# A change to a kernel

A Trainium2 kernel in raw Bass. Each change is traced through the code before it is run; then its result is given, and at the end why.

## The inputs

From the reference program:

~~~python
D_MODEL = 2048
BATCH = 1
SEQ = 256
DEPTH = 1
MEM_LEN = 256
MLA_HEADS = 8
MLA_NOPE_DIM = 128
MLA_ROPE_DIM = 64
MLA_QK_DIM = MLA_NOPE_DIM + MLA_ROPE_DIM
MLA_V_DIM = 128
MLA_Q_RANK = 512
MLA_KV_RANK = 256
SB_HEADS = 8
SB_HEAD_DIM = 128
MLA_OUT = MLA_HEADS * MLA_V_DIM
SB_OUT = SB_HEADS * SB_HEAD_DIM
D_MIX = MLA_OUT + SB_OUT
IN_SPLITS = (MLA_Q_RANK,
             MLA_Q_RANK + MLA_KV_RANK,
             MLA_Q_RANK + MLA_KV_RANK + MLA_ROPE_DIM,
             MLA_Q_RANK + MLA_KV_RANK + MLA_ROPE_DIM + SB_OUT,
             MLA_Q_RANK + MLA_KV_RANK + MLA_ROPE_DIM + 2 * SB_OUT)
IN_COLS = MLA_Q_RANK + MLA_KV_RANK + MLA_ROPE_DIM + 3 * SB_OUT
MEM_HEADS = 4
MEM_HEAD_DIM = 128
N_GROUPS = 4
EXPERTS_PER_GROUP = 8
N_EXPERTS = N_GROUPS * EXPERTS_PER_GROUP
TOP_K = 2
D_EXPERT = 512
Q_BLOCK = 128
ROPE_THETA = 10000.0
EPS = 1e-6
kernel_name = "hymba_mla_stickbreaking_hiermoe_block"
~~~

The reference program's inputs, by name, type and shape:

~~~text
x: float32 [1, 256, 2048]
mem: float32 [1, 256, 2048]
positions: int32 [1, 256]
norm_mix: float32 [1, 2048]
w_in: float32 [1, 2048, 3904]
norm_q_lat: float32 [1, 512]
w_q_b: float32 [1, 512, 1536]
norm_kv_lat: float32 [1, 256]
w_kv_b: float32 [1, 256, 2048]
norm_mla_out: float32 [1, 1024]
norm_sb_out: float32 [1, 1024]
w_out: float32 [1, 2048, 2048]
norm_mem_x: float32 [1, 2048]
norm_mem_src: float32 [1, 2048]
w_mem_q: float32 [1, 2048, 512]
w_mem_kv: float32 [1, 2048, 1024]
w_mem_o: float32 [1, 512, 2048]
norm_ffn: float32 [1, 2048]
w_group: float32 [1, 2048, 4]
b_group: float32 [1, 4]
w_expert_router: float32 [1, 2048, 32]
b_expert: float32 [1, 32]
w_gate: float32 [1, 32, 2048, 512]
w_up: float32 [1, 32, 2048, 512]
w_down: float32 [1, 32, 512, 2048]
norm_final: float32 [2048]
~~~

## The kernel

This version passes the check below. Parts that the changes do not touch are left out, as marked.

~~~python
from contextlib import ExitStack
import concourse.bass as bass
from concourse import mybir
F32 = mybir.dt.float32
F32R = mybir.dt.float32r
I32 = mybir.dt.int32
U32 = mybir.dt.uint32
ALU = mybir.AluOpType
ACT = mybir.ActivationFunctionType
AX = mybir.AxisListType.X
P = 128
SEQ, D = 256, 2048
TT = SEQ // P
KD = D // P
Q_RANK, KV_RANK, ROPE = 512, 256, 64
HEADS, HD = 8, 128
MEM_HEADS = 4
GROUPS, PER_GROUP = 4, 8
EXPERTS = GROUPS * PER_GROUP
FE = 512
# ... lines 21 to 26 stand in the diff
PASS_ROWS = EXPERTS * SLOTS
EPS = 1e-6
# ... lines 29 to 31 left out
RING = 4
BY_GAIN = 3
LAST_BANKS = [[0, 1, 2, 3], [5, 6, 4, 7]]
X_PARTS = 4
OUT_IN_HEAD = {4: (0,), 5: (1,), 6: (2,), 7: (3, 4)}
MIX_TURNS = [(2,), (3, 4), (5,), (6,), (7,), (), (), ()]
UK = 2
UN = 512
Q_LAT, KV_LAT, SB_Q, SB_K, SB_V, Q_PE, Q_NOPE, K_NOPE, V_MLA = 0, 1, 2, 4, 6, 8, 9, 11, 13
MEM_K, MEM_V, W_OUT, MEM_Q, MEM_O, CHUNKS = 15, 16, 17, 25, 26, 30
def chunk_tiles(c):
    if Q_PE <= c < K_NOPE:
        return Q_RANK // P
    if K_NOPE <= c < MEM_K:
        return KV_RANK // P
    if W_OUT <= c < MEM_Q:
        return HEADS
    return MEM_HEADS if c >= MEM_O else KD
def chunk_cols(c):
    return KV_RANK + ROPE if c == KV_LAT else UN
UNITS = []
# ... lines 53 to 57 left out
POS = {unit: n for n, unit in enumerate(UNITS)}
START = [POS[(c, 0)] for c in range(CHUNKS)]
# ... lines 60 to 65 stand in the diff
STANDING = [Q_NOPE, Q_NOPE + 1, K_NOPE, K_NOPE + 1]
BY_VECTOR = list(range(W_OUT, MEM_Q)) + list(range(MEM_O, CHUNKS))
# ... lines 68 to 73 left out
SPLIT_K = dict(SPLITS)
# ... lines 75 to 81 left out
def layer(nc, x, mem, positions, norm_mix, w_in, norm_q_lat, w_q_b, norm_kv_lat, w_kv_b,
# ... lines 83 to 87 left out
    def S(name):
        if name not in sems:
            sems[name] = ctx.enter_context(nc.semaphore(name))
        return sems[name]
    with ctx:
        base = nc.sbuf_base + (-nc.sbuf_base) % 64
        at = [base]
        limit = nc.sbuf_usable_end
        def place(name, shape, dt=F32, offset=None):
            size = 4
            for s in shape[1:]:
                size *= s
            if offset is None:
                offset = at[0]
                at[0] += size + (-size) % 64
            assert offset + size <= limit, (name, offset + size, limit)
            return nc.alloc_sbuf_tensor_at(name, shape, dt, offset=offset)
        x_res = place("x_res", [P, TT, D])
        a_hi_at = at[0]
        a_hi = place("a_hi", [P, KD, SEQ], F32R)
# ... lines 108 to 111 left out
        w_hi = place("w_hi", [P, RING, UK, UN], F32R)
        w_lo = place("w_lo", [P, RING, UK, UN], F32R)
        nat = place("nat", [P, 2, TT, UN])
# ... lines 115 to 125 left out
        before = sb_mask[:, 0:P]
# ... lines 127 to 130 left out
        sums = place("sums", [P, 16])
        rstd = place("rstd", [P, 16])
        rope_cs = place("rope_cs", [P, 2, TT, ROPE // 2])
        small = place("small", [P, 64])
        hot_0 = place("hot_0", [P, TT, SLOTS])
        minus_half = place("minus_half", [P, TT])
# ... lines 137 to 143 stand in the diff
        qsb_t = place("qsb_t", [P, HEADS, SEQ])
        ksb_t = place("ksb_t", [P, HEADS, SEQ])
# ... lines 146 to 159 left out
        mem_junk = place("mem_junk", [P, D], offset=km_at)
        mem_sb = place("mem_sb", [P, TT, D], offset=o_at)
# ... lines 162 to 167 left out
        down = place("down", [P, NJ, D], offset=a_hi_at)
        at[0] = max(at[0], e_at + 5 * 16 * 1024)
# ... lines 170 to 185 left out
        memo_lo = place("memo_lo", [P, MEM_HEADS, SEQ], F32R, offset=w_at + 52 * 1024)
# ... lines 187 to 189 left out
        junk2 = place("junk2", [P, UN], offset=sb_mask_at + 512)
# ... lines 191 to 195 left out
        both = place("both", [P, 36], offset=end_at + 7616)
        xe = place("xe", [P, KD, SLOTS], offset=end_at)
        xe_raw = place("xe_raw", [P, KD, SLOTS], offset=end_at + 2048)
        y_sb = place("y_sb", [P, UN], offset=end_at + 4096)
# ... lines 200 to 202 left out
        comb_t = place("comb_t", [P, TT, P], offset=mla_mask_at)
        act_t = place("act_t", [P, P], offset=mla_mask_at + 1024)
# ... lines 205 to 214 left out
        ps = [ctx.enter_context(nc.psum_tensor(f"ps{i}", [P, 512], F32)) for i in range(8)]
# ... lines 216 to 243 left out
        def chunk_out(c):
            if c in BY_VECTOR:
                return S("chunk_added"), BY_VECTOR.index(c) + 1
            return S("chunk_copied"), sum(1 for d in range(c + 1) if d not in BY_VECTOR)
# ... lines 248 to 278 left out
        SS_MEM, SS_X, SS_Q, SS_KV, SS_A, SS_B, SS_X1, SS_X2, = range(0, 16, 2)
        block = ctx.enter_context(nc.Block())
        @block.sync
        def _(sp):
# ... lines 283 to 420 left out
            for part, (b, q0, q1) in enumerate(((0, 0, 8), (1, 0, 4), (1, 4, 8))):
                sp.wait_ge(S(f"gu_used{b}"), total_2)
                for m, w in enumerate((w_gate, w_up)):
                    rows = w[0, EXPERTS - 1].rearrange("(p k) f -> p (k f)", k=KD)
                    k0 = b * KD // 2
                    sp.dma_start(gu[1][:, m, k0 + q0:k0 + q1, :].rearrange("p k f -> p (k f)"),
                                 rows[:, (k0 + q0) * FE:(k0 + q1) * FE]).then_inc(
                                     S(f"last_loaded{part}"), 16)
            sp.wait_ge(S("down_used"), total_1)
            for half in range(2):
                cols = slice(half * D // 2, (half + 1) * D // 2)
# ... lines 432 to 438 stand in the diff
            for g, (made, need) in ((0, ("final_scaled", 1)), (2, ("final", 1)),
                                    (1, ("final_scaled", 2)), (3, ("final", 2))):
                sp.wait_ge(S(made), need)
                cols = slice(g * UN, (g + 1) * UN)
                sp.dma_start(out[0, 0:P, cols], x_sum[:, 0, cols]).then_inc(S("stored"), 16)
            for half, (scaled, direct) in enumerate(((BY_GAIN, 3), (BY_GAIN, 5))):
                sp.wait_ge(S("final_scaled"), scaled)
                sp.wait_ge(S("final"), direct)
                cols = slice(half * D // 2, (half + 1) * D // 2)
                sp.dma_start(out[0, P:2 * P, cols], x_sum[:, 1, cols]).then_inc(S("stored"), 16)
            sp.wait_ge(S("stored"), 16 * 6)
        @block.tensor
        def _(pe):
            def split_turn(name, src, k_from=0, k_to=None):
                k0, kn = SPLIT0[name], SPLIT_K[name]
# ... lines 454 to 582 left out
            for n, (c, i) in enumerate(LATENT):
                hi, lo = (cq_hi, cq_lo) if c < K_NOPE else (ckv_hi, ckv_lo)
                if c in STANDING:
                    project_standing(c, i, hi, lo)
                else:
# ... lines 588 to 594 stand in the diff
                if h == 0:
                    pe.wait_ge(*chunk_out(V_MLA + 1))
# ... lines 597 to 692 left out
            pe.wait_ge(*chunk_out(MEM_Q - 1))
            split_turn("memx", x_res, KD - 4, KD)
            project_units(MEM_Q, [3], 0, a2_hi, a2_lo)
            def project_tile(c, i, t, hi, lo):
                kn = chunk_tiles(c)
                u = POS[(c, i)]
                acc = ps[acc_bank(c) + t]
                pe.wait_ge(S("w_rounded"), u + 1)
                pe.wait_ge(S("w_split"), u + 1)
                for j in range(UK):
                    k = i * UK + j
                    xh, xl = hi[:, k, t * P:(t + 1) * P], lo[:, k, t * P:(t + 1) * P]
                    wh, wl = w_hi[:, u % RING, j, :], w_lo[:, u % RING, j, :]
                    pe.matmul(acc[:, :], xh, wh, start=(k == 0), stop=False)
                    pe.matmul(acc[:, :], xh, wl, start=False, stop=False)
                    mm = pe.matmul(acc[:, :], xl, wh, start=False, stop=(k == kn - 1))
# ... lines 709 to 714 stand in the diff
                    mm = pe.transpose(ps[5 + t][:, f * P:(f + 1) * P],
                                      nat[:, 1, t, f * P:(f + 1) * P], ident[:, :])
# ... lines 717 to 763 left out
            project_tile(MEM_O, 1, 0, a_hi, memo_lo).then_inc(S("tile_made"), 1)
# ... lines 765 to 769 left out
            project_tile(MEM_O + 1, 1, 0, a_hi, memo_lo).then_inc(S("tile_made"), 1)
            pe.wait_ge(S("memo_lo"), 2)
# ... lines 772 to 774 left out
            def router_turn(q):
                pe.wait_ge(*chunk_out(MEM_O + q))
                for b in range(2):
                    if q >= 1:
                        pe.wait_ge(S("h_copied"), 4 * q - 2 + 2 * b)
                    for i in range(2):
                        for t in range(TT):
                            k = 4 * q + 2 * b + i
                            mm = pe.transpose(ps[4 + b][:, i * SEQ + t * P:i * SEQ + (t + 1) * P],
                                              x_res[:, t, k * P:(k + 1) * P], ident[:, :])
# ... lines 785 to 792 stand in the diff
                mm.then_inc(S("last_turned"), 1)
            def router_logits(q, tiles=range(TT)):
                for t in tiles:
                    for i in range(4):
                        k = 4 * q + i
                        mm = pe.matmul(ps[6 + t][k % 2 * 64:k % 2 * 64 + 64, 0:P], w_r[:, k, :],
                                       h_t[:, q % 2, i, t * P:(t + 1) * P],
                                       start=(k < 2), stop=(k >= KD - 6))
                mm.then_inc(S("logits"), 1)
# ... lines 802 to 806 left out
            project_units(MEM_O + 2, [1], lo=memo_lo)
            pe.wait_ge(S("h_copied"), 4)
# ... lines 809 to 824 stand in the diff
                pe.matmul(ps[2 + t][:, 0:36], parts[:, t * P:(t + 1) * P], both[:, :], start=True, stop=False)
                pe.wait_ge(S("last_copied"), t + 1)
# ... lines 827 to 832 left out
            pe.wait_ge(S("first_chosen"), 1)
# ... lines 834 to 851 stand in the diff
                pe.matmul(ps[2][:, 0:TT * EXPERTS], before, sel, start=True, stop=False)
# ... lines 853 to 857 left out
            def gather(n):
                pe.wait_ge(S("hot_ready"), n + 1)
                pe.wait_ge(S("xe_ready"), n)
# ... lines 861 to 865 left out
                mm.then_inc(S("gathered"), 1)
            def gate_up(b, side, loads, first=False):
                if b == 0:
                    if first:
                        pe.wait_ge(S("gu_loaded0"), FIRST_GU)
                    elif side == 0:
                        pe.wait_ge(S("gu_loaded0"), 32 * loads + FIRST_GU + 32 * len(REFILL) - 64)
                    else:
# ... lines 874 to 880 stand in the diff
                            ps[5][j * SLOTS:(j + 1) * SLOTS, 0:2 * P].rearrange(
# ... lines 882 to 887 left out
            def combine(t, g):
                rows = slice(g * SLOTS, (g + 1) * SLOTS)
                return pe.matmul(ps[g][:, :], comb_t[rows, t, :], y_sb[rows, :], start=True, stop=True)
            def expert(n, side, loads, m=None):
                for b in range(2):
                    if m is not None:
# ... lines 894 to 897 left out
                        for g in range(NJ):
# ... lines 899 to 905 stand in the diff
                    gate_up(b, side, loads, first=m is None)
# ... lines 907 to 933 left out
            def last_expert(n, m):
# ... lines 935 to 937 left out
                def gate_up_part(part, k0, k1):
                    pe.wait_ge(S(f"last_loaded{part}"), 32)
                    for k in range(k0, k1):
                        for j in range(NJ):
                            mm = pe.matmul(
                                ps[5][j * SLOTS:(j + 1) * SLOTS, 0:2 * P].rearrange(
                                    "s (m f) -> s m f", m=2),
# ... lines 945 to 950 stand in the diff
                        for q in range(2):
                            for b in range(2):
                                rows = slice((2 * q + b) * SLOTS, (2 * q + b + 1) * SLOTS)
                                j, n0 = 2 * jj + b, (2 * half + q) * UN
                                mm = pe.matmul(ps[bank][rows, :], act_t[:, j * SLOTS:(j + 1) * SLOTS],
                                               down[:, j, n0:n0 + UN], start=(jj == 0), stop=(jj == 1))
                    mm.then_inc(S("last_down_made"), 1)
                def combine_half(half, t):
                    for q in range(2):
                        rows = slice(2 * q * SLOTS, 2 * (q + 1) * SLOTS)
                        pe.matmul(ps[LAST_BANKS[t][2 * half + q]][:, :], comb_t[rows, t, :],
                                  y_sb[rows, :], start=(half == 0 or t == 1), stop=True).then_inc(
                                      S("last_combined"), 1)
# ... lines 964 to 995 left out
                down_half(0, 7)
                pe.wait_ge(S("last_y"), 1)
# ... lines 998 to 1009 stand in the diff
                                  max_val=MAX_PASSES * EXPERTS // 2 - 1)
# ... lines 1011 to 1015 left out
        def _(sc):
            done = [0]
            def rounded(upto):
                for u in range(done[0], min(upto, len(UNITS))):
# ... lines 1020 to 1024 left out
                    if u >= RING:
                        sc.wait_ge(S("w_used"), u - RING + 1)
# ... lines 1027 to 1029 left out
            def square(src, acc, junk):
                sc.activation(junk, src, ACT.Square, accum_out=acc).then_inc(S("squared"), 1)
            sq = [0]
# ... lines 1033 to 1067 left out
            def x_squares(q, chunk_junk, tiles=range(TT)):
                for t in tiles:
                    if xsq[0]:
                        sc.wait_ge(S("x_squared"), xsq[0])
                    sc.activation(chunk_junk[:, :], x_res[:, t, q * UN:(q + 1) * UN], ACT.Square,
                                  accum_out=chunk_ss[:, t, q:q + 1]).then_inc(S("x_squared"), 1)
                    xsq[0] += 1
# ... lines 1075 to 1104 left out
            for c in range(Q_LAT, Q_PE):
# ... lines 1106 to 1111 left out
                elif c == KV_LAT:
                    chunk_copy(c, lambda t: c_kv[:, t, :], SS_X)
                    sc.wait_ge(*chunk_out(c))
                    squares_of(c_kv[:, :, 0:KV_RANK], SS_KV, junk[:, 0:KV_RANK])
                    sc.dma_start(mem_sb[:, :, :], mem[0].rearrange("(t p) d -> p t d", p=P)).then_inc(
# ... lines 1117 to 1124 left out
                else:
                    n0 = (c - SB_V) * UN
                    chunk_copy(c, lambda t: v_sb[:, t, n0:n0 + UN], SS_X)
                if c == SB_K:
# ... lines 1129 to 1134 stand in the diff
                    split_head("mem", 16, START[Q_PE], k_from=2 * n, k_to=2 * n + 2)
                if POS[(c, i)] + 1 < DONE[c]:
# ... lines 1137 to 1139 left out
                elif c in STANDING:
                    sc.wait_ge(S("w_used"), DONE[c])
                    for b in range(2):
                        ins = sc.activation(standing_dst(c)[:, 2 * b:2 * b + 2, :].rearrange("p h t -> p (h t)"),
                                            ps[acc_bank(c) + b][:, :], ACT.Copy)
                    ins.then_inc(S("chunk_copied"), 1)
# ... lines 1146 to 1154 stand in the diff
                    sc.wait_ge(S("heads_summed"), h - 1)
                sc.activation((head_sq if h else head_sum)[:, :, :], o_t[:, h:KD:HEADS, :],
                              ACT.Square).then_inc(S("head_squared"), 1)
            for i in range(HEADS + 1):
# ... lines 1159 to 1177 left out
                if i >= 1:
# ... lines 1179 to 1181 left out
                    sc.activation(pt_mla[:, :], ps[4][:, 0:BLK], ACT.Copy).then_inc(
                        S("probs_copied"), 1)
                if i < HEADS:
                    sc.wait_ge(S("mla_max"), h + 1)
                    for t, cols in enumerate((slice(0, P), slice(P, BLK))):
                        ins = sc.activation(p_mla[:, h % 2, cols], p_mla[:, h % 2, cols], ACT.Exp,
                                            bias=row_n[:, h, t:t + 1],
# ... lines 1189 to 1194 stand in the diff
                for n in OUT_IN_HEAD.get(i, ()):
                    out_head(n)
# ... lines 1197 to 1257 left out
            for q in range(1, 4):
                rounded(DONE[MEM_O + q - 1] + RING)
                sc.wait_ge(*chunk_out(MEM_O + q - 1))
                x_squares(q - 1, junk2)
            sc.wait_ge(S("h_turned"), 6)
            sc.wait_ge(S("logits"), 1)
            for i in (2, 3):
                sc.activation(h_t[:, 0, i, :], ps[5][:, i % 2 * SEQ:(i % 2 + 1) * SEQ], ACT.Copy,
# ... lines 1266 to 1277 stand in the diff
            sc.activation(rt[:, 674:676], rt[:, 672:674], ACT.Exp).then_inc(S("second_exp"), 1)
            def expert(n, m=None):
# ... lines 1280 to 1286 left out
                sc.activation(comb_t[:, :, :], ps[6][:, 0:TT * P].rearrange(
                    "p (t a) -> p t a", t=TT), ACT.Copy).then_inc(S("bank6_copied"), 1)
                sc.wait_ge(S("down_used"), n + 1)
                sc.activation(y_sb[:, :], ps[7][:, :], ACT.Copy).then_inc(S("y_copied"), 1)
# ... lines 1291 to 1300 left out
            sc.dma_start(g_row[:, :], norm_final[0:D // 2].rearrange("(a d) -> a d", a=1)).then_inc(
                S("final_row_loaded"), 16)
            for g in range(2):
                sc.wait_ge(S("final_gain_spread"), g + 1)
                sc.activation(g_fin[:, g * UN:(g + 1) * UN], ps[4][:, :], ACT.Copy).then_inc(
# ... lines 1306 to 1308 left out
            sc.activation(comb_t[:, :, :], ps[6][:, 0:TT * P].rearrange("p (t a) -> p t a", t=TT),
                          ACT.Copy).then_inc(S("last_comb_copied"), 1)
# ... lines 1311 to 1313 left out
            def last_y(half, bank):
# ... lines 1315 to 1321 stand in the diff
                sc.activation(squares[:, :], src, ACT.Square, accum_out=chunk_ss[:, t, g:g + 1]
                              ).then_inc(S("final_squared"), 1)
            last_y(0, 7)
            for i, (t, g) in enumerate(((0, 0), (0, 1), (1, 0))):
                sc.wait_ge(S("last_added"), i + 1)
# ... lines 1327 to 1333 stand in the diff
            for i, (t, g) in enumerate(((0, 0), (0, 1), (1, 0))):
# ... lines 1335 to 1339 left out
        def _(ve):
# ... lines 1341 to 1354 left out
            def split_rest(name, g0, a0=0, hi=a_hi, lo=a_lo, k_from=0, k_to=None):
                k0, kn = SPLIT0[name], SPLIT_K[name]
# ... lines 1357 to 1364 left out
            def out_rest(n):
                p = OUT_PAIRS[n]
                ve.wait_ge(S("out_hi"), 2 * n + 2)
                for i in range(2):
                    k = 2 * p + i
                    ve.scalar_tensor_tensor(
                        out=a_lo[:, k, :], in0=o_t[:, k, :], scalar=g_t[:, 54 + k:55 + k],
                        in1=a_hi[:, k, :], op0=ALU.mult, op1=ALU.subtract).then_inc(S("out_lo"), 1)
            def copy_turned(c):
                dst = None if c == KV_LAT else turned_dst(c)
                for b in range(1 if c == KV_LAT else 2):
                    m = bank0[c] + b
                    ve.wait_ge(S("turned"), m + 1)
                    if c == KV_LAT:
                        ve.wait_ge(S("kpe_cleared"), 1)
                        for side in range(2):
                            rows = slice(side * ROPE, (side + 1) * ROPE)
                            ins = ve.tensor_copy(kpe_t[rows, side, :], ps[turn_bank(m)][rows, 0:SEQ])
                        ins.then_inc(S("turn_copied"), 1)
# ... lines 1384 to 1393 stand in the diff
                    a = rt_a[:, 0, 0:n].rearrange("p (h c) -> p h c", h=heads)
                    b = rt_a[:, 1, 0:n].rearrange("p (h c) -> p h c", h=heads)
                    d = rt_a[:, 2, 0:n].rearrange("p (h c) -> p h c", h=heads)
                    e = rt_a[:, 3, 0:n].rearrange("p (h c) -> p h c", h=heads)
                    ve.tensor_tensor(a, x1(t), cb, ALU.mult)
                    ve.tensor_tensor(b, x2(t), sb, ALU.mult)
                    ve.tensor_tensor(d, x2(t), cb, ALU.mult)
                    link(ve.tensor_tensor(e, x1(t), sb, ALU.mult))
                    ve.tensor_tensor(dst1(t), a, b, ALU.subtract)
                    link(ve.tensor_tensor(dst2(t), d, e, ALU.add))
# ... lines 1404 to 1446 left out
            for c in range(Q_LAT, Q_PE):
# ... lines 1448 to 1450 left out
                if SB_Q <= c - 1 < SB_V:
# ... lines 1452 to 1454 left out
                    if c - 1 == SB_K + 1:
# ... lines 1456 to 1458 left out
                        ve.wait_ge(*chunk_out(KV_LAT))
# ... lines 1460 to 1463 left out
                        ve.tensor_copy(kn[:, :, ROPE:2 * ROPE], kn[:, :, 0:ROPE]).then_inc(
                            S("roped"), 1)
            copy_turned(KV_LAT)
            for n, (c, i) in enumerate(LATENT):
# ... lines 1468 to 1481 stand in the diff
                ve.tensor_copy(o_t[:, h:KD:HEADS, :],
                               ps[6][:, :].rearrange("p (m t) -> p m t", m=2)).then_inc(S("o_copied"), 1)
            ve.wait_ge(S("w_used"), START[MEM_K])
            for i in range(HEADS + 1):
                if i >= 1:
                    h = i - 1
                    ve.wait_ge(S("sb_later"), h + 1)
                    ve.tensor_tensor(sb_b[:, h % 2], ps[5][:, 0:BLK], sb_b[:, h % 2],
                                     ALU.add).then_inc(S("sb_summed"), 1)
# ... lines 1491 to 1538 left out
            def add_chunk(c, n0):
                ve.wait_ge(S("w_used"), DONE[c])
                for t in range(TT):
                    xs = x_res[:, t, n0:n0 + UN]
                    ins = ve.tensor_tensor(xs, ps[acc_bank(c) + t][:, :], xs, ALU.add)
                ins.then_inc(S("chunk_added"), 1)
            def add_heads(c):
                q, g = divmod(c - W_OUT, 2)
                col = (SS_A, SS_B)[g]
                ve.wait_ge(S("w_used"), DONE[c])
                for t in range(TT):
                    xs = x_res[:, t, q * UN:(q + 1) * UN]
# ... lines 1551 to 1557 left out
                if g == 0:
                    ve.wait_ge(S("half_added"), 2 * q + 2)
                    ve.sem_inc(S("chunk_added"), 1)
# ... lines 1561 to 1566 stand in the diff
            def memx_rests(q):
                split_rest("memx", 32, hi=a2_hi, lo=a2_lo, k_from=4 * q, k_to=4 * q + 4)
# ... lines 1569 to 1586 left out
            def mem_max(t, p):
                ve.wait_ge(S("mem_scored"), 2 * t + p + 1)
                heads = slice(2 * p, 2 * p + 2)
# ... lines 1590 to 1636 left out
            def add_tile(c, t):
                xs = x_res[:, t, (c - MEM_O) * UN:(c - MEM_O + 1) * UN]
                return ve.tensor_tensor(xs, ps[acc_bank(c) + t][:, :], xs, ALU.add)
            for q in range(2):
                ve.wait_ge(S("tile_made"), q + 1)
                add_tile(MEM_O + q, 0)
            for q in range(2):
                if q == 0:
                    split_w(DONE[MEM_O] + RING - 1)
                ve.wait_ge(S("w_used"), DONE[MEM_O + q])
                add_tile(MEM_O + q, 1).then_inc(S("chunk_added"), 1)
# ... lines 1648 to 1653 left out
            def last_copy(t):
                ve.wait_ge(S("last_turned"), t + 1)
                ve.wait_ge(S("logits"), 2)
                ve.tensor_tensor(h_t[:, 1, :, t * P:(t + 1) * P],
                                 ps[4 + t][:, :].rearrange("p (i t) -> p i t", i=4),
                                 g_t[:, 82:86].rearrange("p (i a) -> p i a", a=1).to_broadcast([P, 4, P]),
                                 ALU.mult).then_inc(S("last_copied"), 1)
            ve.tensor_tensor(both[:, :], ident[:, 0:36], ident[:, 64:100], ALU.add).then_inc(
                S("both_made"), 1)
# ... lines 1663 to 1672 stand in the diff
                for d in dims:
                    n *= d
# ... lines 1675 to 1736 left out
            def turn_slots(bank, k0, k1):
                kn = k1 - k0
                link(ve.transpose(xe_raw[:, k0:k1, :],
                                  ps[bank][:, 0:kn * SLOTS].rearrange("p (q k) -> p k q", k=kn)))
# ... lines 1741 to 1750 stand in the diff
            for i in range(2):
                ins = ve.tensor_tensor(picks[:, i],
                                       bc(iota32[:, :].rearrange("p (a e) -> p a e", a=1), TT, EXPERTS),
                                       bc(ei[:, :, i:i + 1], TT, EXPERTS), ALU.is_equal)
            link(ins)
# ... lines 1756 to 1761 stand in the diff
                link(ve.tensor_reduce(gsum, gexp, AX, ALU.add))
                link(ve.tensor_scalar(den, r2, 1.0, None, ALU.add))
# ... lines 1764 to 1880 left out
            def last_add(count, t, g):
                ve.wait_ge(S("last_combined"), count)
                xs = x_sum[:, t, g * UN:(g + 1) * UN]
                ve.tensor_tensor(xs, ps[LAST_BANKS[t][g]][:, :], xs, ALU.add).then_inc(
                    S("last_added"), 1)
            for i in range(4):
                last_add(i + 1, i // 2, i % 2)
            def last_square(count, g):
                if count:
                    ve.wait_ge(S("vector_squared"), count)
                xs = x_sum[:, 1, g * UN:(g + 1) * UN]
                ve.scalar_tensor_tensor(out=squares_v[:, :], in0=xs, scalar=1.0, in1=xs, op0=ALU.mult,
                                        op1=ALU.mult, accum_out=chunk_ss[:, 1, g:g + 1]).then_inc(
                                            S("vector_squared"), 1)
# ... lines 1895 to 1907 stand in the diff
            ve.wait_ge(S("final_gain_loaded"), 16)
            for t, g in ((0, 2), (0, 3), (1, 1), (1, 2), (1, 3)):
                ve.wait_ge(S("final_rstd"), t + 1)
                cols = slice(g * UN, (g + 1) * UN)
                src = x_sum[:, t, cols] if t else ps[LAST_BANKS[t][g]][:, :]
                ve.scalar_tensor_tensor(out=x_sum[:, t, cols], in0=src, scalar=rstd[:, t:t + 1],
                                        in1=g_fin[:, cols], op0=ALU.mult, op1=ALU.mult).then_inc(
                                            S("final"), 1)
        @block.gpsimd
        def _(gp):
# ... lines 1918 to 1925 left out
            half = ROPE // 2
# ... lines 1927 to 1941 left out
            link(gp.iota(iota32[:, :], [[1, SLOTS]], base=0, channel_multiplier=0,
                         allow_small_or_imprecise_dtypes=True))
# ... lines 1944 to 1949 stand in the diff
                    r = rstd[:, col:col + TT]
                    link(gp.tensor_scalar(r, sums[:, col:col + TT], 1.0 / width, EPS, ALU.mult, ALU.add))
                    ins = gp.tensor_tensor(r, r, minus_half[:, :], ALU.pow)
                ins.then_inc(S("rstd"), 1)
# ... lines 1954 to 1960 left out
            norms([SS_Q], Q_RANK, "squared", 2 * TT)
# ... lines 1962 to 1968 stand in the diff
                gp.wait_ge(S("head_squared"), h + 1)
                if h >= 2:
                    gp.wait_ge(S("heads_summed"), h - 1)
                gp.tensor_tensor(head_sum[:, :, :], head_sum[:, :, :], head_sq[:, :, :],
                                 ALU.add).then_inc(S("heads_summed"), 1)
            for i in range(HEADS + 1):
# ... lines 1975 to 1979 left out
                if i < HEADS:
# ... lines 1981 to 1986 stand in the diff
            add_squares(HEADS - 1)
# ... lines 1988 to 2041 left out
~~~

## The check

Each version is built for the chip and then run in the instruction-level simulator with its race detector on. The run must end, and the outputs must be finite and agree with the reference within bounds. A version can fail by a data race, a semaphore race, a deadlock, NaN or inf, wrong values, a read of memory that it has not written, or a refusal by the build. The simulator fills memory that was never written with NaN and refuses most reads of bytes that still belong to an earlier tile.

## Change 1, to the kernel above

~~~diff
--- before.py
+++ after.py
@@ -21,6 +21,8 @@
 SLOTS = 32
 NJ = P // SLOTS
 MAX_PASSES = SEQ // SLOTS
+HALF_BANK = (1, 3)
+FIRST_PARTS = [(4, 0, 4), (7, 4, 8), (6, 8, 16)]
 REFILL = [(0, 2), (2, 4), (4, 8), (8, 16)]
 FIRST_GU, SECOND_GU = 16 * 11, 16 * 14
 AHEAD = 3
@@ -60,6 +62,7 @@
 DONE = [POS[(c, chunk_tiles(c) // UK - 1)] + 1 for c in range(CHUNKS)]
 EARLY_AT = [START[W_OUT + 2] + 4 + 2 * n for n in range(12)] + [START[MEM_Q] + 5 + n for n in range(4)]
 LATENT = [(c, i) for c in range(Q_PE, MEM_K) for i in range(chunk_tiles(c) // UK)]
+ROPE_AT = [(Q_NOPE, 0), (Q_NOPE + 1, 0)]
 MEM_UNITS = [(c, i) for c in (MEM_K, MEM_V) for i in range(KD // UK)]
 OUT_PAIRS = [0, 1, 4, 2, 5, 6, 3, 7]
 TURNED = [SB_Q, SB_Q + 1, SB_K, SB_K + 1, KV_LAT, Q_PE, MEM_K, MEM_Q]
@@ -137,7 +140,7 @@
         iota32 = place("iota32", [P, SLOTS])
         gate_w = place("gate_w", [P, 2, TT])
         rel = place("rel", [P, 2, TT])
-        chunk_ss = place("chunk_ss", [P, TT, 4])
+        chunk_ss = place("chunk_ss", [P, TT, 5])
         n_iter = place("n_iter", [P, 4], I32)
         pos_i = place("pos_i", [P, TT], I32)
         e_at = at[0]
@@ -432,7 +435,7 @@
                 wd = w_down[0, EXPERTS - 1].rearrange("(p j) d -> p j d", j=NJ)
                 for j in range(NJ):
                     sp.dma_start(down[:, j, cols], wd[:, j, cols]).then_inc(
-                        S(f"last_down{half}{j // 2}"), 16)
+                        S(f"last_down{half}{j // 2 if half == 0 else j // 3}"), 16)
             sp.wait_ge(S("gu_used1"), total_1)
             sp.dma_start(g_fin[:, D // 2:D], norm_final[D // 2:D].rearrange("(a d) -> a d", a=1).to_broadcast(
                 [P, D // 2])).then_inc(S("final_gain_loaded"), 16)
@@ -588,7 +591,7 @@
                     project_units(c, [i], 0, hi, lo)
                 if n < KD // 2:
                     split_turn("mem", mem_sb, 2 * n, 2 * n + 2)
-                if (c, i) == (Q_NOPE + 1, 0):
+                if (c, i) == (K_NOPE + 1, 0):
                     turn(Q_PE)
             def scores(h):
                 s, z = ps[0], ps[1]
@@ -709,6 +712,21 @@
                 if t == TT - 1:
                     mm.then_inc(S("w_used"), 1)
                 return mm
+            def project_halves(c, i, t, hi, lo):
+                u = POS[(c, i)]
+                for half in range(2):
+                    cols = slice(half * UN // 2, (half + 1) * UN // 2)
+                    acc = ps[HALF_BANK[half]][:, 0:UN // 2]
+                    for j in range(UK):
+                        k = i * UK + j
+                        xh, xl = hi[:, k, t * P:(t + 1) * P], lo[:, k, t * P:(t + 1) * P]
+                        wh, wl = w_hi[:, u % RING, j, cols], w_lo[:, u % RING, j, cols]
+                        pe.matmul(acc, xh, wh, start=(k == 0), stop=False)
+                        pe.matmul(acc, xh, wl, start=False, stop=False)
+                        mm = pe.matmul(acc, xl, wh, start=False, stop=(k == chunk_tiles(c) - 1))
+                    if half == 0 and i == chunk_tiles(c) // UK - 1:
+                        mm.then_inc(S("tile_made"), 1)
+                mm.then_inc(S("w_used"), 1)
             def turn_queries(t):
                 pe.wait_ge(S(f"queries_copied{t}"), 1)
                 for f in range(MEM_HEADS):
@@ -785,8 +803,10 @@
                     mm.then_inc(S("h_turned"), 1)
             def last_turn(t):
                 pe.wait_ge(S("h_copied"), 12)
-                pe.wait_ge(*((S("tile_added"), 1) if t == 0 else chunk_out(CHUNKS - 1)))
+                pe.wait_ge(*((S("tile_added"), 1) if t == 0 else (S("last_half_added"), 1)))
                 for i in range(4):
+                    if t == 1 and i == 2:
+                        pe.wait_ge(*chunk_out(CHUNKS - 1))
                     k = KD - 4 + i
                     mm = pe.transpose(ps[4 + t][:, i * P:(i + 1) * P], x_res[:, t, k * P:(k + 1) * P],
                                       ident[:, :])
@@ -809,16 +829,17 @@
             router_logits(0)
             pe.wait_ge(*chunk_out(bank_user(MEM_O + 3)))
             project_tile(MEM_O + 3, 0, 0, a_hi, memo_lo)
-            project_tile(MEM_O + 3, 0, 1, a_hi, memo_lo)
             router_turn(2)
+            project_halves(MEM_O + 3, 0, 1, a_hi, memo_lo)
             pe.wait_ge(S("h_copied"), 8)
             router_logits(1)
             project_tile(MEM_O + 3, 1, 0, a_hi, memo_lo).then_inc(S("tile_made"), 1)
-            project_tile(MEM_O + 3, 1, 1, a_hi, memo_lo)
+            project_halves(MEM_O + 3, 1, 1, a_hi, memo_lo)
             last_turn(0)
             pe.wait_ge(S("h_copied"), 12)
-            router_logits(2)
+            router_logits(2, (0,))
             last_turn(1)
+            router_logits(2, (1,))
             pe.wait_ge(S("both_made"), 1)
             for t in range(TT):
                 pe.wait_ge(S("logits_copied"), t + 1)
@@ -834,18 +855,17 @@
             pe.matmul(ps[2][:, 0:TT], before, chosen_0, start=True, stop=False)
             pe.matmul(ps[2][:, 1:TT], ones[:, :], chosen_0[:, 0:1], start=False, stop=True).then_inc(
                 S("first_ranked"), 1)
-            def gather_first():
-                pe.wait_ge(S("last_copied"), TT)
-                for half in range(2):
-                    for t in range(TT):
-                        pe.wait_ge(S("hot_0_ready"), t + 1)
-                        for g in range(NJ):
-                            rows = x_res[:, t, g * UN:(g + 1) * UN].rearrange("p (q k) -> p q k", k=KD)
-                            mm = pe.matmul(ps[4 + 2 * half][g * SLOTS:(g + 1) * SLOTS, 0:2 * P].rearrange(
-                                               "s (q k) -> s q k", k=KD // 2),
-                                           hot_0[:, t, :], rows[:, :, half * KD // 2:(half + 1) * KD // 2],
-                                           start=(t == 0), stop=(t == TT - 1))
-                    mm.then_inc(S("half_gathered" if half == 0 else "gathered"), 1)
+            def gather_first(n):
+                bank, k0, k1 = FIRST_PARTS[n]
+                for t in range(TT):
+                    pe.wait_ge(S("hot_0_ready"), t + 1)
+                    for g in range(NJ):
+                        rows = x_res[:, t, g * UN:(g + 1) * UN].rearrange("p (q k) -> p q k", k=KD)
+                        mm = pe.matmul(ps[bank][g * SLOTS:(g + 1) * SLOTS, 0:SLOTS * (k1 - k0)].rearrange(
+                                           "s (q k) -> s q k", k=k1 - k0),
+                                       hot_0[:, t, :], rows[:, :, k0:k1],
+                                       start=(t == 0), stop=(t == TT - 1))
+                mm.then_inc(S("gathered" if k1 == KD else "part_gathered"), 1)
             def rank_all():
                 pe.wait_ge(S("chosen"), 1)
                 sel = rt[:, 528:528 + TT * EXPERTS]
@@ -874,7 +894,9 @@
                         pe.wait_ge(S("gu_loaded1"), 32 * loads + SECOND_GU - 32)
                 for kk in range(KD // 2):
                     k = b * (KD // 2) + kk
-                    if first and k == REFILL[1][1]:
+                    if first and k == FIRST_PARTS[1][1]:
+                        gather_first(2)
+                        pe.wait_ge(S("part_ready"), 2)
                         rank_all()
                     for j in range(NJ):
                         mm = pe.matmul(
@@ -899,7 +921,7 @@
                             mm = combine(b, g)
                         mm.then_inc(S("combined"), 1)
                     if m is None:
-                        pe.wait_ge(*((S("half_ready"), 1) if b == 0 else (S("xe_ready"), 1)))
+                        pe.wait_ge(*((S("part_ready"), 1) if b == 0 else (S("xe_ready"), 1)))
                     elif b == 0:
                         pe.wait_ge(S("xe_ready"), n + 1)
                         pe.wait_ge(S("act_ready"), n)
@@ -945,6 +967,29 @@
                                 xe[:, k, :], gu[1][:, :, k, j * P:(j + 1) * P],
                                 start=(k == 0), stop=(k == KD - 1))
                     return mm
+                def down_second(bank):
+                    for j in range(NJ):
+                        if j == 0:
+                            pe.wait_ge(S("last_down10"), 48)
+                        if j == 3:
+                            pe.wait_ge(S("last_down11"), 16)
+                        for r in range(4):
+                            n0 = 2 * UN + r * UN // 2
+                            mm = pe.matmul(ps[bank][r * SLOTS:(r + 1) * SLOTS, 0:UN // 2],
+                                           act_t[:, j * SLOTS:(j + 1) * SLOTS],
+                                           down[:, j, n0:n0 + UN // 2], start=(j == 0), stop=(j == 3))
+                    mm.then_inc(S("last_down_made"), 1)
+                def combine_second():
+                    for phase in range(2):
+                        if phase:
+                            pe.wait_ge(S("last_combined"), 2 * TT + NJ)
+                        for q in range(2):
+                            for t in range(TT):
+                                r = 2 * q + (t + phase) % 2
+                                rows, c0 = slice(r * SLOTS, (r + 1) * SLOTS), r % 2 * UN // 2
+                                pe.matmul(ps[LAST_BANKS[t][2 + q]][:, c0:c0 + UN // 2], comb_t[rows, t, :],
+                                          y_sb[rows, 0:UN // 2], start=(t == 1),
+                                          stop=(t == 1 or phase == 1)).then_inc(S("last_combined"), 1)
                 def down_half(half, bank):
                     for jj in range(2):
                         pe.wait_ge(S(f"last_down{half}{jj}"), 32)
@@ -998,12 +1043,13 @@
                 combine_half(0, 0)
                 combine_half(0, 1)
                 pe.wait_ge(S("last_added"), 1)
-                down_half(1, 0)
+                down_second(0)
                 pe.wait_ge(S("last_y"), 2)
-                combine_half(1, 0)
                 pe.wait_ge(S("final_gain_copied"), 2)
-                combine_half(1, 1)
-            gather_first()
+                combine_second()
+            pe.wait_ge(S("last_copied"), TT)
+            gather_first(0)
+            gather_first(1)
             expert(0, 0, 1)
             pe.wait_ge(S("routed"), 1)
             pairs = pe.value_load(n_iter[0:1, 2:3], min_val=EXPERTS // 2 - 1,
@@ -1129,6 +1175,10 @@
                     split_head("q", 48, hi=cq_hi)
                 if c == SB_K + 1:
                     split_head("kv", 52, hi=ckv_hi)
+            def mem_squares(t):
+                square(mem_sb[:, t], sums[:, SS_MEM + t:SS_MEM + t + 1], mem_junk[:, :])
+                sq[0] += 1
+                sc.wait_ge(S("squared"), sq[0])
             for n, (c, i) in enumerate(LATENT):
                 rounded(POS[(c, i)] + RING)
                 if n < KD // 2:
@@ -1146,9 +1196,8 @@
                 else:
                     t = c - V_MLA
                     chunk_copy(c, lambda s: v_mla[:, s, t * UN:(t + 1) * UN])
-                    square(mem_sb[:, t], sums[:, SS_MEM + t:SS_MEM + t + 1], mem_junk[:, :])
-                    sq[0] += 1
-                    sc.wait_ge(S("squared"), sq[0])
+                    if t == 0:
+                        mem_squares(t)
             def head_square(h):
                 sc.wait_ge(S("o_copied"), h + 1)
                 if h >= 2:
@@ -1189,6 +1238,8 @@
                                             accum_out=row_s[:, h, t:t + 1])
                     ins.then_inc(S("mla_probs"), 1)
                     rounded(START[MEM_K] + 2 * i + RING)
+                if i == 0:
+                    mem_squares(1)
                 if i == 3:
                     sc.wait_ge(S("rstd"), 4)
                     to_nat(MEM_K, SS_MEM)
@@ -1266,12 +1317,17 @@
                               scale=g_t[:, 78 + i:79 + i]).then_inc(S("h_copied"), 1)
             sc.wait_ge(S("tile_added"), 1)
             x_squares(3, junk2, (0,))
+            for half, ready in enumerate(((S("last_half_added"), 1), chunk_out(CHUNKS - 1))):
+                sc.wait_ge(*ready)
+                sc.wait_ge(S("x_squared"), xsq[0])
+                sc.activation(junk2[:, 0:UN // 2],
+                              x_res[:, 1, 3 * UN + half * UN // 2:3 * UN + (half + 1) * UN // 2],
+                              ACT.Square, accum_out=chunk_ss[:, 1, 3 + half:4 + half]).then_inc(S("x_squared"), 1)
+                xsq[0] += 1
             for t in range(TT):
-                sc.wait_ge(S("logits"), 3)
+                sc.wait_ge(S("logits"), 3 + t)
                 sc.activation(parts[:, t * P:(t + 1) * P], ps[6 + t][:, 0:P], ACT.Copy).then_inc(
                     S("logits_copied"), 1)
-            sc.wait_ge(*chunk_out(CHUNKS - 1))
-            x_squares(3, junk2, (1,))
             sc.wait_ge(S("logits_ready"), 1)
             sc.activation(rt[:, 664:672], rt[:, 656:664], ACT.Exp).then_inc(S("group_exp"), 1)
             sc.wait_ge(S("second_gap"), 1)
@@ -1315,7 +1371,8 @@
                 sc.wait_ge(S("last_down_made"), half + 1)
                 if half:
                     sc.wait_ge(S("last_combined"), 2 * TT)
-                sc.activation(y_sb[:, :], ps[bank][:, :], ACT.Copy).then_inc(S("last_y"), 1)
+                n = UN if half == 0 else UN // 2
+                sc.activation(y_sb[:, 0:n], ps[bank][:, 0:n], ACT.Copy).then_inc(S("last_y"), 1)
             def last_square(count, t, g, src):
                 if count:
                     sc.wait_ge(S("final_squared"), count)
@@ -1327,7 +1384,7 @@
                 last_square(i, t, g, x_sum[:, t, g * UN:(g + 1) * UN])
             last_y(1, 0)
             for g in (2, 3):
-                sc.wait_ge(S("last_combined"), 3 + g)
+                sc.wait_ge(S("last_combined"), 2 * TT + 2 * NJ)
                 last_square(1 + g, 0, g, ps[LAST_BANKS[0][g]][:, :])
             sc.wait_ge(S("last_added"), 5)
             last_square(5, 1, 2, x_sum[:, 1, 2 * UN:3 * UN])
@@ -1384,10 +1441,10 @@
                     else:
                         ve.tensor_copy(dst[:, 2 * b:2 * b + 2, :].rearrange("p h t -> p (h t)"),
                                        ps[turn_bank(m)][:, :]).then_inc(S("turn_copied"), 1)
-            def rope(dst1, dst2, x1, x2, heads):
+            def rope(dst1, dst2, x1, x2, heads, tiles=range(TT)):
                 c = rope_cs[:, 0]
                 s = rope_cs[:, 1]
-                for t in range(TT):
+                for t in tiles:
                     cb = c[:, t:t + 1, :].to_broadcast([P, heads, ROPE // 2])
                     sb = s[:, t:t + 1, :].to_broadcast([P, heads, ROPE // 2])
                     n = heads * ROPE // 2
@@ -1468,14 +1525,16 @@
                 split_w(POS[(c, i)] + RING)
                 if n < KD // 2:
                     split_rest("mem", 16, k_from=2 * n, k_to=2 * n + 2)
-                if (c, i) == (Q_PE, 1):
-                    j = TURNED.index(Q_PE)
-                    ve.wait_ge(*chunk_out(Q_PE))
-                    qn = nat[:, j % 2].rearrange("p t (h c) -> p t h c", c=ROPE)
+                if (c, i) in ROPE_AT:
+                    t = ROPE_AT.index((c, i))
+                    if t == 0:
+                        ve.wait_ge(*chunk_out(Q_PE))
+                    qn = nat[:, TURNED.index(Q_PE) % 2].rearrange("p t (h c) -> p t h c", c=ROPE)
                     rope(lambda t: qn[:, t, :, 0:half], lambda t: qn[:, t, :, half:ROPE],
-                         lambda t: qn[:, t, :, 0:half], lambda t: qn[:, t, :, half:ROPE], HEADS)
-                    ve.tensor_copy(small[:, 62:63], small[:, 33:34]).then_inc(S("roped"), 1)
-                if (c, i) == (Q_NOPE + 1, 0):
+                         lambda t: qn[:, t, :, 0:half], lambda t: qn[:, t, :, half:ROPE], HEADS, (t,))
+                    if t == TT - 1:
+                        ve.tensor_copy(small[:, 62:63], small[:, 33:34]).then_inc(S("roped"), 1)
+                if (c, i) == (K_NOPE + 1, 0):
                     copy_turned(Q_PE)
             def o_copy(h):
                 ve.wait_ge(S("o_made"), h + 1)
@@ -1561,6 +1620,7 @@
                 else:
                     ins.then_inc(S("chunk_added"), 1)
             def x_sums(col, squares_):
+                ve.wait_ge(S("chunk_ss_cleared"), 1)
                 ve.wait_ge(S("x_squared"), squares_)
                 ve.tensor_reduce(sums[:, col:col + TT].rearrange("p (t a) -> p t a", a=1),
                                  chunk_ss[:, :, :], AX, ALU.add).then_inc(S("sums_made"), 1)
@@ -1663,10 +1723,15 @@
             router_copy(2)
             ve.wait_ge(S("tile_made"), 3)
             add_tile(MEM_O + 3, 0).then_inc(S("tile_added"), 1)
+            def add_half(half):
+                xs = x_res[:, 1, 3 * UN + half * UN // 2:3 * UN + (half + 1) * UN // 2]
+                return ve.tensor_tensor(xs, ps[HALF_BANK[half]][:, 0:UN // 2], xs, ALU.add)
+            ve.wait_ge(S("tile_made"), 4)
+            add_half(0).then_inc(S("last_half_added"), 1)
             ve.wait_ge(S("w_used"), DONE[MEM_O + 3])
-            add_tile(MEM_O + 3, 1).then_inc(S("chunk_added"), 1)
+            add_half(1).then_inc(S("chunk_added"), 1)
             last_copy(0)
-            x_sums(SS_X2, 8 * TT)
+            x_sums(SS_X2, 8 * TT + 1)
             last_copy(1)
             def field(a, *dims):
                 n = 1
@@ -1741,10 +1806,9 @@
                 gb = g_ffn[:, k0:k1].rearrange("p (k a) -> p k a", a=1)
                 return ve.tensor_tensor(xe[:, k0:k1, :], xe_raw[:, k0:k1, :], bc(gb, kn, SLOTS), ALU.mult)
             ve.wait_ge(S("ffn_gain_loaded"), 16)
-            ve.wait_ge(S("half_gathered"), 1)
-            turn_slots(4, 0, KD // 2).then_inc(S("half_ready"), 1)
-            ve.wait_ge(S("gathered"), 1)
-            turn_slots(6, KD // 2, KD).then_inc(S("xe_ready"), 1)
+            for n, (bank, k0, k1) in enumerate(FIRST_PARTS[0:2]):
+                ve.wait_ge(S("part_gathered"), n + 1)
+                turn_slots(bank, k0, k1).then_inc(S("part_ready"), 1)
             for t in range(TT):
                 ins = ve.max_index(ei[:, t, :], em8[:, t, :], in_group[:, t, :])
             link(ins)
@@ -1756,6 +1820,9 @@
             ve.tensor_tensor(sel, picks[:, 0], picks[:, 1], ALU.add).then_inc(S("chosen"), 1)
             ve.tensor_tensor(gap.rearrange("p (t a) -> p t a", a=1), em8[:, :, 1:2], em8[:, :, 0:1],
                              ALU.subtract).then_inc(S("second_gap"), 1)
+            ve.wait_ge(S("gathered"), 1)
+            bank, k0, k1 = FIRST_PARTS[2]
+            turn_slots(bank, k0, k1).then_inc(S("xe_ready"), 1)
             def gates():
                 ve.wait_ge(S("group_exp"), 1)
                 ve.wait_ge(S("second_exp"), 1)
@@ -1895,13 +1962,13 @@
             def last_sum(t, by_scalar, by_vector):
                 ve.wait_ge(S("final_squared"), by_scalar)
                 ve.wait_ge(S("vector_squared"), by_vector)
-                ve.tensor_reduce(sums[:, t:t + 1], chunk_ss[:, t, :], AX, ALU.add).then_inc(
+                ve.tensor_reduce(sums[:, t:t + 1], chunk_ss[:, t, 0:4], AX, ALU.add).then_inc(
                     S("final_summed"), 1)
             ve.wait_ge(S("last_added"), 4)
             last_square(0, 1)
-            last_add(7, 1, 2)
+            last_add(2 * TT + 2 * NJ, 1, 2)
             last_sum(0, 5, 1)
-            last_add(8, 1, 3)
+            last_add(2 * TT + 2 * NJ, 1, 3)
             ve.wait_ge(S("last_added"), 6)
             last_square(1, 3)
             last_sum(1, 6, 2)
@@ -1944,6 +2011,7 @@
             gp.sem_inc(S("consts"), 1)
             gp.memset(kpe_t[:, :, :], 0.0).then_inc(S("kpe_cleared"), 1)
             gp.memset(minus_half[:, :], -0.5)
+            gp.memset(chunk_ss[:, :, 4:5], 0.0).then_inc(S("chunk_ss_cleared"), 1)
             def norms(cols, width, made, count):
                 gp.wait_ge(S(made), count)
                 for col in cols:
@@ -1962,7 +2030,6 @@
             scale_latent(c_q, Q_RANK, SS_Q, 2)
             norms([SS_KV], KV_RANK, "squared", 3 * TT)
             scale_latent(c_kv, KV_RANK, SS_KV, 3)
-            norms([SS_MEM], D, "squared", 4 * TT)
             def diagonals(v):
                 return v.rearrange("p (b c) -> p b c", c=P)[:, 0:3:2, :]
             def add_squares(h):
@@ -1981,6 +2048,8 @@
                     gp.wait_ge(S("sb_logs"), i + 1)
                     gp.tensor_tensor(diagonals(sb_m[:, :]), diagonals(sb_m[:, :]),
                                      diagonals(sb_mask[:, :]), ALU.mult).then_inc(S("sb_masked"), 1)
+                if i == 1:
+                    norms([SS_MEM], D, "squared", 4 * TT)
                 if 3 <= i < HEADS:
                     add_squares(i - 2)
             add_squares(HEADS - 2)
~~~

### Trace

1. Hunks, in order.
- Constants HALF_BANK=(1,3), FIRST_PARTS (banks 4, 7, 6), ROPE_AT.
- chunk_ss grows from [P,TT,4] to [P,TT,5].
- sp: last_down1x split 3+1.
- pe: turn(Q_PE) moved to (K_NOPE+1,0).
- pe: project_halves into ps[1], ps[3]; tile_made, w_used.
- last_turn waits last_half_added, then chunk_out at i=2.
- pe order: project_halves twice, router_logits(2) split by tile.
- gather_first(n): ps[4], ps[7], ps[6]; part_gathered, gathered.
- gate_up first: gather_first(2), part_ready 2; expert waits part_ready 1.
- down_second (ps[0]), combine_second (LAST_BANKS[t][2+q]).
- sc: mem_squares(1) moved into the head loop; split x squares; logits 3+t; last_y width; last_combined 12.
- ve: rope per tile; x_sums waits chunk_ss_cleared; add_half; turn_slots in parts; last_sum 0:4; last_add 12.
- gp: memset of chunk_ss column 4; norms([SS_MEM]) moved to i==1.

2. last_down counts. Half 0: j//2 gives 32 on each of last_down00, last_down01, as down_half waits. Half 1: j=0,1,2 give last_down10=48, j=3 gives last_down11=16. down_second waits 48 and 16, both full totals. Consistent.

3. chunk_ss column 4. gp clears it; x_sums waits chunk_ss_cleared 1. The SS_X1 sum reads zeros there. Later sc writes [1,3] and [1,4] by halves; [0,4] stays 0. x_squared: 8 in the first round, 6 for q=0..2, 1 for (3,t=0), 2 halves: 17 = 8*TT+1. Is the sc write of [1,4] ordered after the memset and the first reduce? It waits chunk_out(CHUNKS-1), raised by ve after its first x_sums, which waited on the memset. last_sum reads 0:4, so the stale half sum in column 4 is left out of the final norm.

4. project_halves banks. Are ps[1] and ps[3] free? router_turn uses 4,5 and logits 6,7, so the MEM_O chunks accumulate in 0..3; acc_bank is left out. With pairs alternating (0,1),(2,3), MEM_O+3 shares its pair with MEM_O+1, and one of banks 1, 3 is tile 1 of MEM_O+2. ve reads that in the add that raises chunk_added for MEM_O+2. The diff places `router_turn(2)` before project_halves, and it begins `pe.wait_ge(*chunk_out(MEM_O + q))` with q=2. That closes it; bank_user covers the other bank. Tile 0 sits in an even bank, distinct from 1 and 3. The w_rounded/w_split waits come from project_tile(…, t=0) for the same unit u just before. w_used is raised once per unit, as t==TT-1 did. tile_made: 1, 2 earlier, 3 at tile 0, 4 at half 0 of i=1. add_half(0) reads ps[1] while pe writes ps[3]: different banks. add_half(1) waits w_used DONE.

5. last_turn(1). k=12,13 cover columns 1536..1791, written by add_half(0), waited via last_half_added; k=14,15 wait chunk_out. logits: 1, 2, then 3 (tile 0), 4 (tile 1); sc waits 3+t. sc reads ps[6] while pe writes ps[7]. `stop=(k >= KD - 6)` ends the group at q=2; the last block goes through last_copied. last_copy overwrites h_t[:,1], read by router_logits(1), behind `logits` 2. Is there a cycle through sc? sc waits last_half_added and chunk_out from ve, which wait on pe's projections. None.

6. gather_first banks. Part 0 writes ps[4] after `last_copied` TT, as before. Part 1 writes ps[7], last read by sc's logits copy t=1; pe waited logits_copied 2. Shapes: 32*4=128 columns, (q=32,k=4), rows[:, :, 4:8]. Each g writes its own quadrant with start at t==0; the Trainium skill, PSUM — Partial Sum Buffer, states groups in different quadrants of one bank are independent. ve reads ps[7] in turn_slots; the next pe writes of ps[7] come after `part_ready` 2. Part 2 writes ps[6] after logits_copied 1, and ve reads it before xe_ready 1, same as before.

7. Deadlock in gate_up. pe at k=4: gather_first(2), wait part_ready 2 (ve needs part_gathered 2, already raised), rank_all waits chosen (ve raises after part_ready). ve then waits gathered 1, raised before rank_all. b=1 waits xe_ready 1. xe_raw slices 0:4, 4:8, 8:16 are disjoint. The old rank_all stood at REFILL[1][1]=4, the same k. No cycle; gathered and xe_ready counts are unchanged.

8. down_second. ps[0] is written after `last_added` 1 (ve's read of LAST_BANKS[0][0]). Quadrant r holds columns 1024+256r. y_sb[:,0:256] is overwritten after last_combined 4, all half-0 readers done; the wait on 4 is met only by the four combine_half increments, since combine_second depends on last_y 2.

9. combine_second by hand. Phase 0: (q0,t0) r=0 bank 2 cols 0:256; (q0,t1) r=1 bank 4 cols 256:512; (q1,t0) r=2 bank 3 cols 0; (q1,t1) r=3 bank 7 cols 256. Four row tiles, four banks. Phase 1, after count 8: (q0,t0) r=1 bank 2 cols 256; (q0,t1) r=0 bank 4 cols 0; r=3 bank 3; r=2 bank 7. Output column 1024+512q+256(r%2) = 1024+256r, matching step 8. The Trainium skill, TensorE: Matmul & The Clock Gate, states matmuls finish in order, and the wait on 8 separates different row tiles into one bank. For t=1, phase 1's start clears bits only; phase 0's data in the other half stays readable. For t=0, start=False accumulates, as `start=(half == 0 or t == 1)` did; the seeding of banks 2, 3 is left out. comb_t rows: old used rows 64q..64q+64 over two partial sums; new uses one 32-row block holding the full j sum, so each block must hold the same slot weights, as `combine(t, g)` uses it. Total 4+8=12=2*TT+2*NJ. Bank 7 was read by last_y(0,7) before last_y 1; bank 4 is guarded by final_gain_copied 2.

10. mem squares. squared order is unchanged: count 8 arrives at sc i==0, after mla_probs. gp waits it at i==1; sc's i==0 needs only earlier gp work. rstd stays 4th; sc waits it at i==3. Is mem_sb, `offset=o_at`, overwritten by o_copy(0) before mem_squares(1) reads mem_sb[:,1]? o_copy(0) writes o_t[:,0] and o_t[:,8]; index 8 starts at byte 8192, exactly mem_sb[:,1]. It waits o_made 1, from pe's head-0 output, which needs probs_copied 1, raised by sc at i=1, after `sc.wait_ge(S("squared"), sq[0])` at i=0. That chain orders it, provided pe's o_made matmul follows that copy; those lines are left out. mem_junk aliases km_at, written by MEM_K's turn, which follows to_nat at i==3, later on sc.

11. rope move. The ve.rope tile 0 at (Q_NOPE,0), tile 1 at (Q_NOPE+1,0); roped rises once. turn(Q_PE) and copy_turned move together to (K_NOPE+1,0). STANDING chunks copy to standing_dst, V chunks to v_mla, so nat is untouched meanwhile. The turn bank's guards are in left-out lines; mem splits (n<8) end before n=9.

12. Forecast. No printed line shows a fault: counts agree, bank reuse is closed by named waits. The riskiest new access is project_halves writing the bank last read for MEM_O+2, closed by router_turn(2)'s chunk_out wait; next is mem_squares(1) against o_copy(0), closed by the squared, probs_copied, o_made chain. A pass is expected, with a data race as the remaining risk.

Verdict before the run: it passes the check (chance of passing: 66 in 100).

### Result

The version passed the check.

## Why change 1 passed

A near version failed with a data race:

~~~text
PsumBankConflict: PSUM bank conflict (core 0): PE WRITE(ps2) and the earlier PE WRITE(ps2) both use PSUM bank 2, partitions 0-31, and nothing orders them: the earlier instruction is PE instruction #5323 and engine PE is only synchronized with PE instructions through #5322. PSUM collision: two Tensor Engine matmuls from different row tiles (stationary operands at SBUF partitions 0 and 32, tiling mode 32x128) write the same PSUM bank quadrant (partitions 0-127 and 0-127) without ordering. The PE array runs different row tiles of one tiling mode concurrently; on trn2 this is NRT error 1004 (PSUM_COLLISION) at 4 or more fp32 columns per matmul and silently wrong sums at 1-2 columns.
[cut]
~~~

From that version to this one (the hunks that bear on the fault; 2 others are left out):

~~~diff
--- before.py
+++ after.py
@@ -980,12 +980,15 @@
                                            down[:, j, n0:n0 + UN // 2], start=(j == 0), stop=(j == 3))
                     mm.then_inc(S("last_down_made"), 1)
-                def combine_second(t):
-                    for r in range(4):
-                        rows, c0 = slice(r * SLOTS, (r + 1) * SLOTS), r % 2 * UN // 2
-                        mm = pe.matmul(ps[LAST_BANKS[t][2 + r // 2]][:, c0:c0 + UN // 2],
-                                       comb_t[rows, t, :], y_sb[rows, 0:UN // 2],
-                                       start=(t == 1), stop=(t == 1 or r % 2 == 1))
-                        if r % 2 == 1:
-                            mm.then_inc(S("last_combined"), 1)
+                def combine_second():
+                    for phase in range(2):
+                        if phase:
+                            pe.wait_ge(S("last_combined"), 2 * TT + NJ)
+                        for q in range(2):
+                            for t in range(TT):
+                                r = 2 * q + (t + phase) % 2
+                                rows, c0 = slice(r * SLOTS, (r + 1) * SLOTS), r % 2 * UN // 2
+                                pe.matmul(ps[LAST_BANKS[t][2 + q]][:, c0:c0 + UN // 2], comb_t[rows, t, :],
+                                          y_sb[rows, 0:UN // 2], start=(t == 1),
+                                          stop=(t == 1 or phase == 1)).then_inc(S("last_combined"), 1)
                 def down_half(half, bank):
                     for jj in range(2):
@@ -1043,7 +1046,6 @@
                 down_second(0)
                 pe.wait_ge(S("last_y"), 2)
-                combine_second(0)
                 pe.wait_ge(S("final_gain_copied"), 2)
-                combine_second(1)
+                combine_second()
             pe.wait_ge(S("last_copied"), TT)
             gather_first(0)
~~~

The tightest place is `combine_second`. Each matmul takes a 32-row slice `comb_t[rows, t, :]` as its stationary operand and writes all 128 partitions of a bank, and two different `r` feed each bank.

The rule comes from the Trainium skill, PSUM — Partial Sum Buffer: different row tiles may not write one bank at the same time, and software must synchronize them. The message agrees, including error 1004 from 4 fp32 columns; these matmuls write 256.

In the near version, `combine_second(0)` sent r=0 and r=1 to `ps[LAST_BANKS[0][2]]`, bank 2, back to back with no wait. Their stationary rows start at partitions 0 and 32, as the message says. It names no function, so this is the likely pair (#5323 the earlier). The other three pairs, in banks 3, 4 and 7, have the same form; the printed message does not name them.

This version picks `r = 2 * q + (t + phase) % 2`. Phase 0 sends r=0,1,2,3 to banks 2, 4, 3, 7, one row tile per bank. Then `pe.wait_ge(S("last_combined"), 2 * TT + NJ)` waits for 8: four increments from `combine_half` and four attached to phase 0's matmuls. Phase 1 therefore reuses each bank only after its first writer has completed. Behaviour on a chip: not run.

The trace in hindsight. Step 9 decided it: banks 2, 4, 3, 7 per phase and the wait on 8 recount correctly. Step 12 ranked `project_halves` riskiest and did not list `combine_second`, where the near version broke.

Step 11 misplaces the turn: "mem splits (n<8) end before n=9". `(K_NOPE + 1, 0)` is n=7, since chunks 8 to 10 give six units and chunk 11 one. The turn follows the last mem split within that same trip.

Resting on left-out lines or guesses: step 3 (the first `x_sums` call, the 8 of the first round), step 4 (`acc_bank`), step 6 (later writes of ps[7]), step 9 (seeding of banks 2 and 3, the `comb_t` blocks), step 10 (`o_t` layout, `o_made`), step 11 (turn bank guards). The pass settles these for the simulator only.

To carry over. When a change splits a matmul into 32-row stationary slices that share PSUM banks, list the bank of each row tile in issue order. Check that two row tiles of one tiling mode writing one bank quadrant have between them a wait that implies the first one's completion, or an explicit drain.
